# A change to a kernel

A Trainium2 kernel in Tile for eight cores. Each change is traced through the code before it is run; then its result is given, and at the end why.

## The inputs

From the reference program:

~~~python
D_MODEL = 1024
BATCH = 1
SEQ = 256
DEPTH = 2
GRID_W = 64
CTX_LEN = 256
MIX_WIDTH = 2 * D_MODEL
SSD_WIDTH = D_MODEL
SSD_HEAD_DIM = 64
SSD_HEADS = SSD_WIDTH // SSD_HEAD_DIM
SSD_GROUPS = 2
SSD_HPG = SSD_HEADS // SSD_GROUPS
SSD_STATE = 128
SSD_CHUNK = 128
CONV_K = 3
CONV_CH = SSD_WIDTH + 2 * SSD_GROUPS * SSD_STATE
GLA_HEADS = 4
GLA_V_WIDTH = MIX_WIDTH - SSD_WIDTH
GLA_K_WIDTH = GLA_V_WIDTH // 2
GLA_DK = GLA_K_WIDTH // GLA_HEADS
GLA_DV = GLA_V_WIDTH // GLA_HEADS
GLA_GATE_RANK = 16
GLA_GATE_NORM = 16.0
GLA_CHUNK = 64
D_FF = 4 * D_MODEL
EPS = 1e-6
IN_COLS = (2 * SSD_WIDTH + 2 * SSD_GROUPS * SSD_STATE + 2 * SSD_HEADS
           + 2 * GLA_K_WIDTH + 2 * GLA_V_WIDTH + 2 * GLA_GATE_RANK)
kernel_name = 'hybrid_ssd_gla_prefix_dit_block'
_drawn_inputs = setup_float32
def setup_float32(seed: int = 0) -> dict:
    key = jax.random.key(0)
    ks = jax.random.split(key, 24)
    D = D_MODEL
    f32 = jnp.float32
    def nrm(k, shape, scale):
        return jax.random.normal(k, shape, f32) * scale
    dt0 = jnp.exp(jax.random.uniform(ks[10], (DEPTH, 2, SSD_HEADS), f32)
                  * (math.log(0.1) - math.log(0.001)) + math.log(0.001))
    return {
        'x': nrm(ks[0], (BATCH, SEQ, D), 1.0),
        'c': nrm(ks[1], (BATCH, D), 1.0),
        'ctx': nrm(ks[2], (BATCH, CTX_LEN, D), 1.0),
        'c_ctx': nrm(ks[3], (D,), 1.0),
        'w_ada': nrm(ks[4], (DEPTH, D, 6 * D), 0.5 * D ** -0.5),
        'b_ada': nrm(ks[5], (DEPTH, 6 * D), 0.02),
        'norm1_g': 1.0 + nrm(ks[6], (DEPTH, D), 0.02),
        'w_in': nrm(ks[7], (DEPTH, D, IN_COLS), D ** -0.5),
        'conv_w': nrm(ks[8], (DEPTH, CONV_K, CONV_K, CONV_CH), 1.0 / CONV_K),
        'conv_b': nrm(ks[9], (DEPTH, CONV_CH), 0.02),
        'dt_bias': dt0 + jnp.log(-jnp.expm1(-dt0)),
        'a_log': jnp.log(jax.random.uniform(ks[11], (DEPTH, 2, SSD_HEADS), f32, minval=1.0, maxval=16.0)),
        'd_skip': 1.0 + nrm(ks[12], (DEPTH, 2, SSD_HEADS), 0.02),
        'ssd_norm_g': 1.0 + nrm(ks[13], (DEPTH, SSD_WIDTH), 0.02),
        'gla_w2': nrm(ks[14], (DEPTH, 2, GLA_GATE_RANK, GLA_K_WIDTH), GLA_GATE_RANK ** -0.5),
        'gla_b2': nrm(ks[15], (DEPTH, 2, GLA_K_WIDTH), 0.02),
        'gla_norm_g': 1.0 + nrm(ks[16], (DEPTH, GLA_DV), 0.02),
        'w_out': nrm(ks[17], (DEPTH, MIX_WIDTH, D), MIX_WIDTH ** -0.5),
        'norm2_g': 1.0 + nrm(ks[18], (DEPTH, D), 0.02),
        'w_ff1': nrm(ks[19], (DEPTH, D, D_FF), D ** -0.5),
        'w_ff2': nrm(ks[20], (DEPTH, D_FF, D), D_FF ** -0.5),
        'final_norm_g': 1.0 + nrm(ks[21], (D,), 0.02),
    }
def setup_float32(seed=0):
    import zlib
    import numpy as np
    out = dict(_drawn_inputs(seed))
    spreads = {}
    factors = {'norm1_g': 4.978,
     'conv_b': 26.261,
     'd_skip': 200.0,
     'ssd_norm_g': 52.018,
     'gla_b2': 8.0,
     'gla_norm_g': 26.95,
     'norm2_g': 12.348,
     'final_norm_g': 20.732}
    for name, (base, spread) in spreads.items():
        noise = np.random.default_rng([zlib.crc32(name.encode()), seed]).standard_normal(out[name].shape)
        drawn = base * np.exp(spread * noise) if base else spread * noise
        out[name] = __import__('jax').numpy.asarray(drawn.astype(out[name].dtype))
    for name, factor in factors.items():
        out[name] = (out[name] * factor).astype(out[name].dtype)
    return out
def setup_inputs():
    return {k: jnp.asarray(v).astype(jnp.bfloat16) for k, v in setup_float32(0).items()}
~~~

## The kernel

This version passes the check below. Parts that the changes do not touch are left out, as marked.

~~~python
import numpy as np
import ml_dtypes
from concourse import mybir
import concourse.bass as bass
BF = mybir.dt.bfloat16
F32 = mybir.dt.float32
U8 = mybir.dt.uint8
AF = mybir.ActivationFunctionType
OP = mybir.AluOpType
AX = mybir.AxisListType
G8 = [list(range(8))]
EPS = 1e-6
CORES = ("core_a", "core_b", "hbm")
def input_shard_spec():
    return {
        "x": (None, CORES, None),
        "ctx": (None, CORES, None),
        "dt_bias": (None, None, CORES),
        "a_log": (None, None, CORES),
        "d_skip": (None, None, CORES),
        "gla_w2": (None, None, None, ("core_a", "core_b")),
        "gla_b2": (None, None, ("core_a", "core_b")),
        "w_ff1": (None, None, CORES),
        "w_ff2": (None, CORES, None),
    }
def _consts():
    rm = np.ones((128, 256), np.float32)
    rm[:, ::64] = 0.0
    p = np.arange(128)
    im = (p[:, None] % 64 == np.arange(64)[None, :]).astype(np.float32)
    sel = np.zeros((128, 2, 128), np.float32)
    sel[0, 0, :] = 1.0
    sel[64, 1, :] = 1.0
    cf = np.concatenate([rm, im, sel.reshape(128, 256)], axis=1)
    ident = np.eye(128, dtype=np.float32)
    ones = np.ones((128, 128), np.float32)
    ms = np.zeros((128, 2, 64), np.float32)
    j = p[:, None] % 64
    i = np.arange(64)[None, :]
    ms[:, 0] = i >= j
    ms[:, 1] = i <= j
    cb = np.concatenate([ident, ones, ms.reshape(128, 128)], axis=1).astype(ml_dtypes.bfloat16)
    mg = np.zeros((128, 2, 128), np.uint8)
    ii = np.arange(128)[None, :]
# ... lines 45 to 48 left out
    return cf, cb, mg.reshape(128, 256)
def bc(ap, axis, n):
    a = ap.unsqueeze(axis)
    s = list(a.shape)
    s[axis] = n
    return a.broadcast_to(s)
def kernel(tc, ins, outs):
    nc = tc.nc
    V, S_, P_, T_ = nc.vector, nc.scalar, nc.gpsimd, nc.tensor
    out = outs[0]
    NOSYNC = mybir.DependencyInfo(mybir.DependencyClass.NoSync, mybir.DependencyReason.DATA)
    def after(a, b, why):
        tc.add_manual_dep(a.ins, b.ins.name, NOSYNC, reason=why)
    last_mm = {}
    def mm(t, o, lhsT, rhs, start, stop):
        i = T_.matmul(o, lhsT, rhs, start=start, stop=stop, skip_group_check=True)
        if id(t) in last_mm:
            after(i, last_mm[id(t)][0], "bank order")
        last_mm[id(t)] = (i, t)
        return i
    cf, cb, mg = _consts()
    d_cf = nc.inline_tensor(cf, name="own_cf")
    d_cb = nc.inline_tensor(cb, name="own_cb")
    d_mg = nc.inline_tensor(mg, name="own_mg")
    with tc.sbuf_pool(name="per", bufs=1) as per, tc.sbuf_pool(name="wk", bufs=2) as wk, \
            tc.psum_pool(name="ps", bufs=8) as pp:
        def PT(shape, dt, name):
            return per.tile(shape, dt, name=name, tag=name)
        OWN = ("raw", "xbc", "actC", "zr", "ug", "pay", "rec", "Hb", "Sb")
        def WT(shape, dt, name):
            nb = int(np.prod(shape[1:])) * (4 if dt == F32 else 2)
            if name.startswith(OWN):
                return wk.tile(shape, dt, name=name, tag=name, bufs=1)
            if nb <= 512:
                return wk.tile(shape, dt, name=name, tag=name, bufs=2)
            tag, b = ("k1", 13) if nb <= 1024 else ("k2", 7) if nb <= 2048 else ("k4", 3)
            return wk.tile(shape, dt, name=name, tag=tag, bufs=b)
        def PS(name, dt=F32):
            return pp.tile([128, 512], dt, name=name, tag="ps")
        pid = nc.sync.partition_id()
        rows2 = PT([128, 128], BF, "rows2")
        rows1 = PT([128, 128], BF, "rows1")
        V.memset(rows2[:], 0.0)
        cF = PT([128, 576], F32, "cF")
        cB = PT([128, 384], BF, "cB")
        cM = PT([128, 256], U8, "cM")
        S_.dma_start(out=cB[:], in_=d_cb[:, :])
        nc.sync.dma_start(out=rows2[88:96, :], in_=ins["c"][0, :].rearrange("(k p) -> k p", p=128))
        nc.sync.dma_start(out=rows2[96:104, :], in_=ins["c_ctx"][:].rearrange("(k p) -> k p", p=128))
        xt = PT([64, 1024], BF, "xt")
        S_.dma_start(out=xt[0:32, :], in_=ins["ctx"][0, :, :])
        S_.dma_start(out=xt[32:64, :], in_=ins["x"][0, :, :])
        ident = cB[:, 0:128]
        ones = cB[:, 128:256]
        msk = cB[:, 256:384].rearrange("p (d i) -> p d i", d=2)
        rm = cF[:, 0:256]
        im = cF[:, 256:320]
        sel = cF[:, 320:576].rearrange("p (h m) -> p h m", h=2)
        mgl = cM[:].rearrange("p (d i) -> p d i", d=2)
        wada = []
        def load_ada(l, chs):
            if len(wada) == l:
                wada.append(PT([128, 8, 6, 128], BF, "wada"))
            for ch in chs:
                nc.sync.dma_start(
                    out=wada[l][:, :, ch, :],
                    in_=ins["w_ada"][l, :, bass.ds(pid * 128 + ch * 1024, 128)].rearrange("(k p) n -> p k n", p=128))
        load_ada(0, (0, 1))
        S_.dma_start(out=rows1[0:96, :], in_=ins["b_ada"][:, :].rearrange("l (k p) -> (l k) p", p=128))
        S_.dma_start(out=rows1[96:112, :], in_=ins["norm1_g"][:, :].rearrange("l (k p) -> (l k) p", p=128))
        S_.dma_start(out=rows1[112:128, :], in_=ins["norm2_g"][:, :].rearrange("l (k p) -> (l k) p", p=128))
        S_.dma_start(out=rows2[0:8, :], in_=ins["final_norm_g"][:].rearrange("(k p) -> k p", p=128))
        nc.sync.dma_start(out=rows2[8:10, :], in_=ins["ssd_norm_g"][:, bass.ds(pid * 128, 128)])
        nc.sync.dma_start(out=rows2[10:12, :], in_=ins["gla_norm_g"][:, bass.ds((pid % 2) * 128, 128)])
        rows3 = PT([64, 128], BF, "rows3")
        for t, base in enumerate((0, 1024, 1280)):
            offs = pid * 128 if t == 0 else (pid // 4) * 128 + base
            for l in range(2):
                r0 = (l * 3 + t) * 9
                nc.sync.dma_start(out=rows3[r0:r0 + 9, :],
                                  in_=ins["conv_w"][l, :, :, bass.ds(offs, 128)].rearrange("a b n -> (a b) n"))
            nc.sync.dma_start(out=rows2[12 + 2 * t:14 + 2 * t, :], in_=ins["conv_b"][:, bass.ds(offs, 128)])
        S_.dma_start(out=rows2[20:24, :], in_=ins["gla_b2"][:, :, :].rearrange("l d n -> (l d) n"))
        S_.dma_start(out=cF[:], in_=d_cf[:, :])
        S_.dma_start(out=cM[:], in_=d_mg[:, :])
        pb = PT([128, 3, 2, 2], BF, "pb")
        for i, nm in enumerate(("dt_bias", "a_log", "d_skip")):
            for h in range(2):
                S_.dma_start(out=pb[64 * h:64 * h + 64, i, :, :],
                             in_=ins[nm][:, :, h].unsqueeze(0).broadcast_to([64, 2, 2]),
                             allow_slow_non_contiguous=True)
        w2p = PT([32, 2, 2, 128], BF, "w2p")
        V.memset(w2p[:], 0.0)
        for d in range(2):
            S_.dma_start(out=w2p[16 * d:16 * d + 16, :, d, :],
                         in_=ins["gla_w2"][:, d, :, :].rearrange("l r n -> r l n"))
        SEC = {"z": 0, "xs": 1024, "B": 2048, "C": 2304, "q": 2592, "k": 3104, "v": 3616, "r": 4640}
        IDX = {n: i for i, n in enumerate(("xs", "B", "C", "z", "r", "k", "q", "v"))}
        win, wdt, wga, wdx = [], [], [], []
        def load_win(l):
            win.append([PT([128, 8, 128], BF, f"win{n}") for n in IDX])
            wdt.append(PT([128, 8, 2, 2], BF, "wdt"))
            wga.append(PT([128, 8, 32], BF, "wga"))
            wdx.append(PT([128, 8, 2, 128], BF, "wdx"))
            src = ins["w_in"][l, :, :].rearrange("(k p) n -> p k n", p=128)
            for n, i in IDX.items():
                if n in ("B", "C"):
                    off = (pid // 4) * 128 + SEC[n]
                elif n in ("q", "k"):
                    off = (pid // 2) * 128 + SEC[n]
                else:
                    off = pid * 128 + SEC[n]
                nc.sync.dma_start(out=win[l][i][:], in_=src[:, :, bass.ds(off, 128)])
                if n == "r":
                    for d in range(2):
                        nc.sync.dma_start(out=wdt[l][:, :, d, :], in_=src[:, :, bass.ds(pid * 2 + 2560 + 16 * d, 2)],
                                          allow_slow_non_contiguous=True)
                    nc.sync.dma_start(out=wga[l][:], in_=src[:, :, 5664:5696])
                    P_.tensor_copy(out=wdx[l][:].rearrange("p k d (h i) -> p (k d h) i", h=2),
                                   in_=bc(wdt[l][:].rearrange("p k d h -> p (k d h)"), 2, 64))
        wout = []
        wf1, wf2 = [], []
        def load_wout(l):
            wout.append([PT([128, 8, 1024], BF, f"wout{j}") for j in range(2)])
            for j in range(2):
                nc.sync.dma_start(out=wout[l][j][:],
                                  in_=ins["w_out"][l, j * 1024:(j + 1) * 1024, :].rearrange("(k p) n -> p k n", p=128))
        def load_rest(l):
            wf1.append(PT([128, 8, 512], BF, "wf1"))
            wf2.append(PT([128, 4, 1024], BF, "wf2"))
            nc.sync.dma_start(out=wf1[l][:], in_=ins["w_ff1"][l, :, :].rearrange("(k p) n -> p k n", p=128))
            nc.sync.dma_start(out=wf2[l][:], in_=ins["w_ff2"][l, :, :].rearrange("(k p) n -> p k n", p=128))
        load_win(0)
        load_ada(0, (2, 3, 4, 5))
        load_wout(0)
        load_rest(0)
        def allgather(dst, src, pat, stream, sizes=None):
            with tc.collective(replica_groups=G8, shared_outs=[dst[:]], sems=1, stream=stream) as cc:
                (rs,) = cc.sems
                inc = cc.remote_dma_broadcast_einops(dst[:], src[:], remote_sem=rs, repeat=pat, sizes=sizes)
                cc.wait_inc(rs, inc, acquire=[dst[:]])
        def alltoall(pairs, stream):
            with tc.collective(replica_groups=G8, shared_outs=[d[:] for d, _ in pairs], sems=1, stream=stream) as cc:
                (rs,) = cc.sems
                inc = 0
                for d, sr in pairs:
                    inc += cc.remote_dma_broadcast_einops(d[:], sr[:], remote_sem=rs, rearrange="R p S f -> S p R f")
                cc.wait_inc(rs, inc, acquire=[d[:] for d, _ in pairs])
        def transp(rows, n, name, dt=F32):
            ps = pp.tile([128, 128], BF, name="psT", tag="ps")
            T_.transpose(ps[:, 0:n], rows[0:n, :], ident[0:n, 0:n])
            t = PT([128, n], dt, name)
            V.tensor_copy(out=t[:], in_=ps[:, 0:n])
            return t
        p2 = transp(rows2, 104, "p2")
        p1 = transp(rows1, 128, "p1")
        p3 = transp(rows3, 54, "p3")
        cs = PT([128, 16], BF, "cs")
        S_.activation(out=cs[:], in_=p2[:, 88:104], func=AF.Silu)
        csv = cs[:].rearrange("p (s k) -> p s k", s=2)
        hres = [PT([128, 8, 32], F32, f"h{s}") for s in range(2)]
        psx = pp.tile([128, 8, 64], BF, name="psx", tag="ps")
        for k in range(8):
            T_.transpose(psx[:, k, :], xt[:, k * 128:(k + 1) * 128], ident[0:64, 0:64])
        for s in range(2):
            V.tensor_copy(out=hres[s][:], in_=psx[:, :, 32 * s:32 * s + 32])
        mod = [PT([128, 6, 8, 2], F32, f"mod{l}") for l in range(2)]
        def ada(l, chs, key):
            n = len(chs)
            ps = PS("psada")
            pv = ps[:, 0:2 * n].rearrange("p (c s) -> p c s", s=2)
            for ci, ch in enumerate(chs):
                for k in range(8):
                    mm(ps, pv[:, ci, :], wada[l][:, k, ch, :], csv[:, :, k], k == 0, k == 7)
            own = PT([128, n * 2], F32, "adao" + key)
            V.tensor_copy(out=own[:], in_=ps[:, 0:2 * n])
            return own
        def ada_fin(l, chs, allv):
            for ci, ch in enumerate(chs):
                V.tensor_tensor(out=mod[l][:, ch, :, :], in0=allv(ci),
                                in1=bc(p1[:, l * 48 + ch * 8:l * 48 + ch * 8 + 8], 2, 2), op=OP.add)
        gsc = {}
        def mkG(l, which):
            base = 96 + 16 * which + 8 * l
            ch = 1 if which == 0 else 4
            t = PT([128, 8, 2], F32, f"G{l}{which}")
            t1 = PT([128, 8, 2], F32, f"Gt{l}{which}")
            V.tensor_scalar(out=t1[:], in0=mod[l][:, ch, :, :], scalar1=1.0, scalar2=None, op0=OP.add)
            V.tensor_tensor(out=t[:], in0=t1[:], in1=bc(p1[:, base:base + 8], 2, 2), op=OP.mult)
            gsc[l, which] = t
        own = ada(0, (0, 1), "a")
        ga_ = PT([128, 8, 4], F32, "adaga")
        allgather(ga_, own, "R p f -> S p R f", "ada")
        gv = ga_[:].rearrange("p k (c s) -> p k c s", s=2)
        ada_fin(0, (0, 1), lambda ci: gv[:, :, ci, :])
        mkG(0, 0)
        diag = [PT([128, 3, 9, 128], BF, f"diag{l}") for l in range(2)]
        dskd = [PT([128, 2, 128], BF, f"dskd{l}") for l in range(2)]
        pbf = PT([128, 3, 2, 2], F32, "pbf")
        V.tensor_copy(out=pbf[:], in_=pb[:])
        for l in range(2):
            for t in range(3):
                for tap in range(9):
                    c0 = (l * 3 + t) * 9 + tap
                    V.tensor_scalar(out=diag[l][:, t, tap, :], in0=ident, scalar1=p3[:, c0:c0 + 1], scalar2=None, op0=OP.mult)
            for d in range(2):
                V.tensor_scalar(out=dskd[l][:, d, :], in0=ident, scalar1=pbf[:, 2, l, d:d + 1], scalar2=None, op0=OP.mult)
        aneg = PT([128, 2, 2], F32, "aneg")
        S_.activation(out=aneg[:], in_=pbf[:, 1, :, :], func=AF.Exp)
        V.tensor_scalar(out=aneg[:], in0=aneg[:], scalar1=-1.0, scalar2=None, op0=OP.mult)
        epsd = PT([128, 1], F32, "epsd")
        V.memset(epsd[:], EPS)
        xbds = [PT([128, 4, 128], BF, f"xbd{s}") for s in range(2)]
        vbds = [PT([128, 2, 2, 128], BF, f"vbd{s}") for s in range(2)]
        attms = [PT([128, 2, 2, 128], BF, f"attm{s}") for s in range(2)]
        for t in xbds + vbds + attms:
            P_.memset(t[:], 0.0)
        def rms(h, key):
            sq = WT([128, 8, 32], BF, "nsq")
            S_.activation(out=sq[:], in_=h[:], func=AF.Square)
            ps = PS("psn")
            for k in range(8):
                mm(ps, ps[:, 0:32], ones, sq[:, k, :], k == 0, k == 7)
            ln = WT([128, 32], F32, "nln")
            S_.activation(out=ln[:], in_=ps[:, 0:32], func=AF.Ln, scale=1.0 / 1024, bias=epsd[:])
            rs = WT([128, 32], F32, "nrs")
            S_.activation(out=rs[:], in_=ln[:], func=AF.Exp, scale=-0.5)
            hn = WT([128, 8, 32], F32, "nhn")
            V.tensor_tensor(out=hn[:], in0=h[:], in1=bc(rs[:], 1, 8), op=OP.mult)
            return hn
        def norm_mod(s, l, which, key):
            hn = rms(hres[s], key)
            si = 1 - s
            sh = mod[l][:, 0 if which == 0 else 3, :, si]
            h2 = WT([128, 8, 32], F32, "nh2")
            V.tensor_tensor(out=h2[:], in0=hn[:], in1=bc(gsc[l, which][:, :, si], 2, 32), op=OP.mult)
            u = WT([128, 8 * 32], BF, "nu")
            V.tensor_tensor(out=u[:].rearrange("p (k t) -> p k t", k=8), in0=h2[:], in1=bc(sh, 2, 32), op=OP.add)
            ug = WT([128, 8, 256], BF, "ug%d" % s)
            allgather(ug, u, "R p (k t) -> S p k (R t)", s, dict(k=8))
            return ug
        def kview(ug, k):
            return ug[:, k, :]
        TAPS = {0: [4, 3, 5], 1: [4, 0, 1, 2, 3, 5, 6, 7, 8]}
        def proj(l, ug, name, ps, off):
            o = ps[:, off:off + 256]
            for k in range(8):
                mm(ps, o, win[l][IDX[name]][:, k, :], kview(ug, k), k == 0, k == 7)
        def phaseA(l, s, ug, full):
            r = {}
            names = ("xs", "B", "C") if full else ("xs", "B")
            raw = WT([128, 3, 256], BF, "raw%d" % s)
            act = WT([128, 2, 4, 2, 64], BF, "xbc%d" % s)
            actC = WT([128, 256], BF, "actC%d" % s)
            for t, n in enumerate(names):
                ps = PS("psraw")
                proj(l, ug, n, ps, 0)
                nc.any.tensor_copy(out=raw[:, t, :], in_=ps[:, 0:256])
            silus = []
            for t, n in enumerate(names):
                ps = PS("pscv")
                taps = TAPS[s]
                nr = 1 if s == 0 else 4
                ncol = 256 // nr
                iv = raw[:, t, :].rearrange("p (r c) -> p r c", r=nr)
                ov = ps[:, 0:256].rearrange("p (r c) -> p r c", r=nr)
                for i, tap in enumerate(taps):
                    dr, dc = tap // 3 - 1, tap % 3 - 1
                    r0, r1 = max(0, -dr), nr - max(0, dr)
                    c0, c1 = max(0, -dc), ncol - max(0, dc)
                    mm(ps, ov[:, r0:r1, c0:c1], diag[l][:, t, tap, :],
                       iv[:, r0 + dr:r1 + dr, c0 + dc:c1 + dc], i == 0, i == len(taps) - 1)
                bcol = p2[:, 12 + 2 * t + l:13 + 2 * t + l]
                if t < 2:
                    silus.append(S_.activation(out=act[:, t, :, :, :], in_=bc(ps[:, 0:256].rearrange("p (c i) -> p c i", c=4), 2, 2),
                                               func=AF.Silu, bias=bcol))
                else:
                    silus.append(S_.activation(out=actC[:], in_=ps[:, 0:256], func=AF.Silu, bias=bcol))
            r["act"] = act
            r["actC"] = actC
            if full:
                zr = WT([128, 2, 256], BF, "zr%d" % s)
                ps = PS("pszr")
                proj(l, ug, "z", ps, 0)
                proj(l, ug, "r", ps, 256)
                silus.append(S_.activation(out=zr[:].rearrange("p a t -> p (a t)"), in_=ps[:], func=AF.Silu))
                r["zr"] = zr
            r["silus"] = silus
            return r
        def softparts(ps_x, bias_bc, name, s, first_after):
            x = WT([128, 2, 256], F32, "sx" + name)
            V.tensor_tensor(out=x[:], in0=ps_x, in1=bias_bc, op=OP.add)
            a = WT([128, 2, 256], F32, "sa" + name)
            i = S_.activation(out=a[:], in_=x[:], func=AF.Abs)
            for f in first_after:
                after(i, f, "act table phase")
            S_.activation(out=a[:], in_=a[:], func=AF.Exp, scale=-1.0)
            S_.activation(out=a[:], in_=a[:], func=AF.Ln, bias=1.0)
            return x, a
        def phaseB(l, s, ug, A_, full, init, first_after):
            act = A_["act"]
            xsT = act[:, 0, :, 0, :]
            CT = A_["actC"][:]
            dup = lambda t, c: act[:, t, c, :, :].rearrange("p a i -> p (a i)")
            res = {}
            psd = PS("psdt")
            for d in range(2):
                o = psd[:, d * 256:(d + 1) * 256]
                for k in range(8):
                    mm(psd, o, wdx[l][:, k, d, :], kview(ug, k), k == 0, k == 7)
            x, ln = softparts(psd[:].rearrange("p (d t) -> p d t", d=2), bc(pbf[:, 0, l, :], 2, 256), "d", s, first_after)
            cd = WT([128, 2, 2, 256], F32, "cd")
            V.scalar_tensor_tensor(out=cd[:, 0, :, :], in0=x[:], scalar=0.0, in1=ln[:], op0=OP.max, op1=OP.add)
            V.tensor_tensor_scan(out=cd[:, 1, 0, :], data0=rm, data1=cd[:, 0, 0, :], initial=0.0, op0=OP.mult, op1=OP.add)
            V.tensor_tensor_scan(out=cd[:, 1, 1, ::-1], data0=rm, data1=cd[:, 0, 1, ::-1], initial=0.0, op0=OP.mult, op1=OP.add)
            cum = cd[:, 1, :, :]
            psg = PS("psga")
            og_ = psg[0:32, 0:256]
            for k in range(8):
                mm(psg, og_, wga[l][:, k, :], kview(ug, k), k == 0, k == 7)
            gab = WT([32, 256], BF, "gab")
            nc.any.tensor_copy(out=gab[:], in_=psg[0:32, 0:256])
            psl = PS("psla")
            for d in range(2):
                mm(psl, psl[:, d * 256:(d + 1) * 256], w2p[:, l, d, :], gab[:], True, True)
            b2 = p2[:, 20 + 2 * l:22 + 2 * l]
            xg, lg = softparts(psl[:].rearrange("p (d t) -> p d t", d=2), bc(b2, 2, 256), "g", s, first_after)
            la = WT([128, 2, 256], F32, "la")
            V.scalar_tensor_tensor(out=la[:], in0=xg[:], scalar=0.0, in1=lg[:], op0=OP.min, op1=OP.subtract)
            bcu = WT([128, 2, 256], F32, "bcu")
            V.tensor_tensor_scan(out=bcu[:, 0, :], data0=rm, data1=la[:, 0, :], initial=0.0, op0=OP.mult, op1=OP.add)
            V.tensor_tensor_scan(out=bcu[:, 1, ::-1], data0=rm, data1=la[:, 1, ::-1], initial=0.0, op0=OP.mult, op1=OP.add)
            psk = PS("pskq")
            proj(l, ug, "k", psk, 0)
            if full:
                proj(l, ug, "q", psk, 256)
            kb = WT([128, 256], BF, "kb")
            nc.any.tensor_copy(out=kb[:], in_=psk[:, 0:256])
            psv = PS("psv")
            for m in range(2):
                for k in range(8):
                    mm(psv, psv[:, m * 128:(m + 1) * 128], ug[:, k, m * 128:(m + 1) * 128],
                       win[l][IDX["v"]][:, k, :], k == 0, k == 7)
            vv = psv[:, 0:256].rearrange("p (m n) -> p m n", m=2)
            vbd = vbds[s]
# ... lines 394 to 442 left out
            for d in range(2):
# ... lines 444 to 446 left out
                H = init[0][d][0] if init else None
                entry[d][cs_[d][0]] = init[0][d][1] if init else None
                for i, c in enumerate(cs_[d][:nst]):
# ... lines 450 to 460 left out
                    H = Hn
# ... lines 462 to 479 left out
            pskt = pp.tile([128, 512], BF, name="pskt", tag="ps")
# ... lines 481 to 487 left out
            for d in range(2):
# ... lines 489 to 491 left out
                H = init[1][d][0] if init else None
                gentry[d][cs_[d][0]] = init[1][d][1] if init else None
                for i, c in enumerate(cs_[d][:nst]):
# ... lines 495 to 503 left out
                    H = Hn
# ... lines 505 to 511 left out
            D = WT([128, 2, 4, 64], F32, "D")
# ... lines 513 to 516 left out
            E = WT([128, 2, 4, 64], BF, "E")
            for d in range(2):
                S_.activation(out=E[:, d, :, :], in_=D[:, d, :, :], func=AF.Exp, scale=aneg[:, l, d:d + 1])
            F = WT([128, 2, 256], BF, "F")
# ... lines 521 to 530 left out
            M = WT([128, 2, 4, 64], BF, "M")
# ... lines 532 to 605 left out
            return res
        def outproj(l, s, rec):
            si = 1 - s
            rec, rf = rec
            ss = WT([128, 6, 32], F32, "oss")
            V.tensor_reduce(out=ss[:, 0:2, :], in_=rf[:, :, 0:32].rearrange("p (g s) t -> p g t s", g=2), axis=AX.X, op=OP.add)
            V.tensor_reduce(out=ss[:, 2:6, :], in_=rf[:, :, 32:64].rearrange("p (g s) t -> p g t s", g=4), axis=AX.X, op=OP.add)
            lns = WT([128, 6, 32], F32, "olns")
            S_.activation(out=lns[:, 0:2, :], in_=ss[:, 0:2, :], func=AF.Ln, scale=1.0 / 512, bias=epsd[:])
            S_.activation(out=lns[:, 2:6, :], in_=ss[:, 2:6, :], func=AF.Ln, scale=1.0 / 256, bias=epsd[:])
            rs = WT([128, 6, 32], F32, "ors")
            S_.activation(out=rs[:], in_=lns[:], func=AF.Exp, scale=-0.5)
            hn = WT([128, 2, 8, 32], BF, "ohn")
            V.tensor_tensor(out=hn[:, 0, :, :].rearrange("p (g s) t -> p g s t", g=2),
                            in0=rec[:, :, 0:32].rearrange("p (g s) t -> p g s t", g=2), in1=bc(rs[:, 0:2, :], 2, 4), op=OP.mult)
            V.tensor_tensor(out=hn[:, 1, :, :].rearrange("p (g s) t -> p g s t", g=4),
                            in0=rec[:, :, 32:64].rearrange("p (g s) t -> p g s t", g=4), in1=bc(rs[:, 2:6, :], 2, 2), op=OP.mult)
            ps = PS("psop")
            for ct in range(8):
                for j in range(2):
                    for r in range(8):
                        mm(ps, ps[:, ct * 32:(ct + 1) * 32], wout[l][j][:, r, ct * 128:(ct + 1) * 128], hn[:, j, r, :],
                           j == 0 and r == 0, j == 1 and r == 7)
            resid(l, s, ps, 2)
        def resid(l, s, ps, ch):
            si = 1 - s
            tmp = WT([128, 8, 32], F32, "rtmp")
            V.tensor_tensor(out=tmp[:], in0=ps[:, 0:256].rearrange("p (k t) -> p k t", k=8), in1=bc(mod[l][:, ch, :, si], 2, 32), op=OP.mult)
            V.tensor_tensor(out=hres[s][:], in0=hres[s][:], in1=tmp[:], op=OP.add)
        def ffn(l, s):
            u2 = norm_mod(s, l, 1, "f")
            hid = WT([128, 4, 256], BF, "hid")
            for ct in range(4):
                ps = PS("psf1")
                o = ps[:, 0:256]
                for k in range(8):
                    mm(ps, o, wf1[l][:, k, ct * 128:(ct + 1) * 128], kview(u2, k), k == 0, k == 7)
                rl = WT([128, 256], BF, "rl")
                S_.activation(out=rl[:], in_=ps[:, 0:256], func=AF.Relu)
                V.tensor_tensor(out=hid[:, ct, :], in0=rl[:], in1=ps[:, 0:256], op=OP.mult)
            snd = WT([128, 8, 256], BF, "fsnd")
            sv = snd[:].rearrange("p r (c t) -> p c r t", c=8)
            for c2 in range(4):
                ps = PS("psf2")
                for ci in range(2):
                    ct = 2 * c2 + ci
                    for k in range(4):
                        mm(ps, ps[:, ci * 256:(ci + 1) * 256], wf2[l][:, k, ct * 128:(ct + 1) * 128], hid[:, k, :], k == 0, k == 3)
                nc.any.tensor_copy(out=sv[:, 2 * c2:2 * c2 + 2, :, :], in_=ps[:].rearrange("p (c r t) -> p c r t", c=2, r=8))
            rcv = WT([128, 8, 256], BF, "frcv")
            alltoall([(rcv, snd)], s)
            ps = PS("psrs")
            for r in range(8):
                mm(ps, ps[:, 0:256], ident, rcv[:, r, :], r == 0, r == 7)
            resid(l, s, ps, 5)
        ug = [norm_mod(s, 0, 0, "u") for s in range(2)]
        A0 = [phaseA(0, s, ug[s], True) for s in range(2)]
        allsil = A0[0]["silus"] + A0[1]["silus"]
        r0 = phaseB(0, 0, ug[0], A0[0], True, None, allsil)
        r1 = phaseB(0, 1, ug[1], A0[1], True, r0["fin"], allsil)
        own = PT([128, 20], F32, "adao2")
        oa = ada(0, (2, 3, 4, 5), "b")
        load_ada(1, range(6))
        load_win(1)
        ob = ada(1, range(6), "c")
        V.tensor_copy(out=own[:, 0:8], in_=oa[:])
        V.tensor_copy(out=own[:, 8:20], in_=ob[:])
        gb_ = PT([128, 8, 20], F32, "adagb")
        allgather(gb_, own, "R p f -> S p R f", "ada")
        gv2 = gb_[:].rearrange("p k (c s) -> p k c s", s=2)
        ada_fin(0, (2, 3, 4, 5), lambda ci: gv2[:, :, ci, :])
        ada_fin(1, range(6), lambda ci: gv2[:, :, 4 + ci, :])
        mkG(0, 1)
        mkG(1, 0)
        mkG(1, 1)
        outproj(0, 0, r0["rec"])
        ffn(0, 0)
        outproj(0, 1, r1["rec"])
        ffn(0, 1)
        load_wout(1)
        load_rest(1)
        ugc = norm_mod(0, 1, 0, "u")
        Ac = phaseA(1, 0, ugc, False)
        rc = phaseB(1, 0, ugc, Ac, False, None, Ac["silus"])
        ugl = norm_mod(1, 1, 0, "u")
        Al = phaseA(1, 1, ugl, True)
        rl_ = phaseB(1, 1, ugl, Al, True, rc["fin"], Al["silus"])
        outproj(1, 1, rl_["rec"])
        ffn(1, 1)
        hn = rms(hres[1], "fin")
        fo = PT([128, 8 * 32], BF, "fo")
        V.tensor_tensor(out=fo[:].rearrange("p (k t) -> p k t", k=8), in0=hn[:], in1=bc(p2[:, 0:8], 2, 32), op=OP.mult)
        fg = PT([128, 8, 256], BF, "fg")
        allgather(fg, fo, "R p (k t) -> S p k (R t)", 1, dict(k=8))
        for m in range(2):
            ps = pp.tile([128, 1024], BF, name="psout", tag="ps")
# ... lines 702 to 708 left out
~~~

## The check

Each version is built for the chip and then run in the instruction-level simulator with its race detector on. The run must end, and the outputs must be finite and agree with the reference within bounds. A version can fail by a data race, a semaphore race, a deadlock, NaN or inf, wrong values, a read of memory that it has not written, or a refusal by the build. The simulator fills memory that was never written with NaN and refuses most reads of bytes that still belong to an earlier tile. Tile gives a tile its slot at its first write; tiles of one tag take their slots in the order in which the code first writes them, while other ready work may be reordered; a deadlock over slots is found when the kernel is built.

## Change 1, to the kernel above

~~~diff
--- before.py
+++ after.py
@@ -15,6 +15,11 @@
     return {
         "x": (None, CORES, None),
         "ctx": (None, CORES, None),
+        "c": (None, CORES),
+        "c_ctx": (CORES,),
+        "w_ada": (None, CORES, None),
+        "ssd_norm_g": (None, CORES),
+        "gla_norm_g": (None, "hbm"),
         "dt_bias": (None, None, CORES),
         "a_log": (None, None, CORES),
         "d_skip": (None, None, CORES),
@@ -86,18 +91,22 @@
         def PS(name, dt=F32):
             return pp.tile([128, 512], dt, name=name, tag="ps")
         pid = nc.sync.partition_id()
-        rows2 = PT([128, 128], BF, "rows2")
+        SYNC = mybir.DependencyInfo(mybir.DependencyClass.Sync, mybir.DependencyReason.DATA)
+        def hold(i, prev):
+            tc.add_manual_dep(i.ins, prev.ins.name, SYNC, reason="paced load")
         rows1 = PT([128, 128], BF, "rows1")
-        V.memset(rows2[:], 0.0)
+        rows2 = PT([32, 128], BF, "rows2")
+        rows3 = PT([64, 128], BF, "rows3")
         cF = PT([128, 576], F32, "cF")
         cB = PT([128, 384], BF, "cB")
         cM = PT([128, 256], U8, "cM")
-        S_.dma_start(out=cB[:], in_=d_cb[:, :])
-        nc.sync.dma_start(out=rows2[88:96, :], in_=ins["c"][0, :].rearrange("(k p) -> k p", p=128))
-        nc.sync.dma_start(out=rows2[96:104, :], in_=ins["c_ctx"][:].rearrange("(k p) -> k p", p=128))
+        csr = PT([128, 2], BF, "csr")
+        nc.sync.dma_start(out=csr[:, 0:1], in_=ins["c"][:, :].rearrange("o p -> p o"), allow_slow_non_contiguous=True)
+        nc.sync.dma_start(out=csr[:, 1:2], in_=ins["c_ctx"][:].unsqueeze(1), allow_slow_non_contiguous=True)
         xt = PT([64, 1024], BF, "xt")
         S_.dma_start(out=xt[0:32, :], in_=ins["ctx"][0, :, :])
         S_.dma_start(out=xt[32:64, :], in_=ins["x"][0, :, :])
+        S_.dma_start(out=cB[:], in_=d_cb[:, :])
         ident = cB[:, 0:128]
         ones = cB[:, 128:256]
         msk = cB[:, 256:384].rearrange("p (d i) -> p d i", d=2)
@@ -105,83 +114,96 @@
         im = cF[:, 256:320]
         sel = cF[:, 320:576].rearrange("p (h m) -> p h m", h=2)
         mgl = cM[:].rearrange("p (d i) -> p d i", d=2)
-        wada = []
-        def load_ada(l, chs):
-            if len(wada) == l:
-                wada.append(PT([128, 8, 6, 128], BF, "wada"))
-            for ch in chs:
-                nc.sync.dma_start(
-                    out=wada[l][:, :, ch, :],
-                    in_=ins["w_ada"][l, :, bass.ds(pid * 128 + ch * 1024, 128)].rearrange("(k p) n -> p k n", p=128))
-        load_ada(0, (0, 1))
-        S_.dma_start(out=rows1[0:96, :], in_=ins["b_ada"][:, :].rearrange("l (k p) -> (l k) p", p=128))
-        S_.dma_start(out=rows1[96:112, :], in_=ins["norm1_g"][:, :].rearrange("l (k p) -> (l k) p", p=128))
-        S_.dma_start(out=rows1[112:128, :], in_=ins["norm2_g"][:, :].rearrange("l (k p) -> (l k) p", p=128))
-        S_.dma_start(out=rows2[0:8, :], in_=ins["final_norm_g"][:].rearrange("(k p) -> k p", p=128))
-        nc.sync.dma_start(out=rows2[8:10, :], in_=ins["ssd_norm_g"][:, bass.ds(pid * 128, 128)])
-        nc.sync.dma_start(out=rows2[10:12, :], in_=ins["gla_norm_g"][:, bass.ds((pid % 2) * 128, 128)])
-        rows3 = PT([64, 128], BF, "rows3")
-        for t, base in enumerate((0, 1024, 1280)):
-            offs = pid * 128 if t == 0 else (pid // 4) * 128 + base
-            for l in range(2):
-                r0 = (l * 3 + t) * 9
-                nc.sync.dma_start(out=rows3[r0:r0 + 9, :],
-                                  in_=ins["conv_w"][l, :, :, bass.ds(offs, 128)].rearrange("a b n -> (a b) n"))
-            nc.sync.dma_start(out=rows2[12 + 2 * t:14 + 2 * t, :], in_=ins["conv_b"][:, bass.ds(offs, 128)])
-        S_.dma_start(out=rows2[20:24, :], in_=ins["gla_b2"][:, :, :].rearrange("l d n -> (l d) n"))
-        S_.dma_start(out=cF[:], in_=d_cf[:, :])
-        S_.dma_start(out=cM[:], in_=d_mg[:, :])
+        wada = {}
+        lastload = []
+        def load_ada(l, part):
+            lo, hi, tg = (0, 2048, "wadaA") if part == 0 else (2048, 6144, "wadaB")
+            wada[l, part] = PT([128, hi - lo], BF, tg)
+            for c0 in range(lo, hi, 2048):
+                i = nc.sync.dma_start(out=wada[l, part][:, c0 - lo:c0 - lo + 2048], in_=ins["w_ada"][l, :, c0:c0 + 2048])
+                lastload.append(i)
+        load_ada(0, 0)
+        pid = nc.sync.partition_id()
+        P_.dma_start(out=rows1[0:96, :], in_=ins["b_ada"][:, :].rearrange("l (k p) -> (l k) p", p=128))
+        P_.dma_start(out=rows1[96:112, :], in_=ins["norm1_g"][:, :].rearrange("l (k p) -> (l k) p", p=128))
+        P_.dma_start(out=rows1[112:128, :], in_=ins["norm2_g"][:, :].rearrange("l (k p) -> (l k) p", p=128))
+        nc.sync.dma_start(out=rows3[0:18, :], in_=ins["conv_w"][:, :, :, bass.ds(pid * 128, 128)].rearrange("l a b n -> (l a b) n"))
+        offg = (pid // 4) * 128
+        for t, base in ((1, 1024), (2, 1280)):
+            nc.sync.dma_start(out=rows3[18 * t:18 * t + 18, :],
+                              in_=ins["conv_w"][:, :, :, bass.ds(offg + base, 128)].rearrange("l a b n -> (l a b) n"))
+        def small_loads():
+            P_.dma_start(out=rows2[0:8, :], in_=ins["final_norm_g"][:].rearrange("(k p) -> k p", p=128))
+            P_.dma_start(out=rows2[8:10, :], in_=ins["ssd_norm_g"][:, :])
+            P_.dma_start(out=rows2[10:12, :], in_=ins["gla_norm_g"][:, :])
+            P_.dma_start(out=rows2[20:24, :], in_=ins["gla_b2"][:, :, :].rearrange("l d n -> (l d) n"))
+            for t, base in enumerate((0, 1024, 1280)):
+                offs = pid * 128 if t == 0 else (pid // 4) * 128 + base
+                nc.sync.dma_start(out=rows2[12 + 2 * t:14 + 2 * t, :], in_=ins["conv_b"][:, bass.ds(offs, 128)])
+            P_.dma_start(out=cF[:], in_=d_cf[:, :])
+            P_.dma_start(out=cM[:], in_=d_mg[:, :])
+            for i, nm in enumerate(("dt_bias", "a_log", "d_skip")):
+                for h in range(2):
+                    P_.dma_start(out=pb[64 * h:64 * h + 64, i, :, :],
+                                 in_=ins[nm][:, :, h].unsqueeze(0).broadcast_to([64, 2, 2]),
+                                 allow_slow_non_contiguous=True)
+            for d in range(2):
+                P_.dma_start(out=w2p[16 * d:16 * d + 16, :, d, :],
+                             in_=ins["gla_w2"][:, d, :, :].rearrange("l r n -> r l n"))
         pb = PT([128, 3, 2, 2], BF, "pb")
-        for i, nm in enumerate(("dt_bias", "a_log", "d_skip")):
-            for h in range(2):
-                S_.dma_start(out=pb[64 * h:64 * h + 64, i, :, :],
-                             in_=ins[nm][:, :, h].unsqueeze(0).broadcast_to([64, 2, 2]),
-                             allow_slow_non_contiguous=True)
         w2p = PT([32, 2, 2, 128], BF, "w2p")
         V.memset(w2p[:], 0.0)
-        for d in range(2):
-            S_.dma_start(out=w2p[16 * d:16 * d + 16, :, d, :],
-                         in_=ins["gla_w2"][:, d, :, :].rearrange("l r n -> r l n"))
         SEC = {"z": 0, "xs": 1024, "B": 2048, "C": 2304, "q": 2592, "k": 3104, "v": 3616, "r": 4640}
         IDX = {n: i for i, n in enumerate(("xs", "B", "C", "z", "r", "k", "q", "v"))}
         win, wdt, wga, wdx = [], [], [], []
-        def load_win(l):
+        def win_alloc(l):
             win.append([PT([128, 8, 128], BF, f"win{n}") for n in IDX])
             wdt.append(PT([128, 8, 2, 2], BF, "wdt"))
             wga.append(PT([128, 8, 32], BF, "wga"))
             wdx.append(PT([128, 8, 2, 128], BF, "wdx"))
+        def load_win(l, names, held=None):
             src = ins["w_in"][l, :, :].rearrange("(k p) n -> p k n", p=128)
-            for n, i in IDX.items():
-                if n in ("B", "C"):
-                    off = (pid // 4) * 128 + SEC[n]
-                elif n in ("q", "k"):
-                    off = (pid // 2) * 128 + SEC[n]
-                else:
-                    off = pid * 128 + SEC[n]
-                nc.sync.dma_start(out=win[l][i][:], in_=src[:, :, bass.ds(off, 128)])
-                if n == "r":
+            for n in names:
+                if n == "dt":
                     for d in range(2):
-                        nc.sync.dma_start(out=wdt[l][:, :, d, :], in_=src[:, :, bass.ds(pid * 2 + 2560 + 16 * d, 2)],
-                                          allow_slow_non_contiguous=True)
-                    nc.sync.dma_start(out=wga[l][:], in_=src[:, :, 5664:5696])
+                        j = nc.sync.dma_start(out=wdt[l][:, :, d, :], in_=src[:, :, bass.ds(pid * 2 + 2560 + 16 * d, 2)],
+                                              allow_slow_non_contiguous=True)
+                        if held:
+                            hold(j, held)
                     P_.tensor_copy(out=wdx[l][:].rearrange("p k d (h i) -> p (k d h) i", h=2),
                                    in_=bc(wdt[l][:].rearrange("p k d h -> p (k d h)"), 2, 64))
+                    continue
+                if n == "ga":
+                    j = nc.sync.dma_start(out=wga[l][:], in_=src[:, :, 5664:5696])
+                else:
+                    if n in ("B", "C"):
+                        off = (pid // 4) * 128 + SEC[n]
+                    elif n in ("q", "k"):
+                        off = (pid // 2) * 128 + SEC[n]
+                    else:
+                        off = pid * 128 + SEC[n]
+                    j = nc.sync.dma_start(out=win[l][IDX[n]][:], in_=src[:, :, bass.ds(off, 128)])
+                if held:
+                    hold(j, held)
         wout = []
         wf1, wf2 = [], []
         def load_wout(l):
             wout.append([PT([128, 8, 1024], BF, f"wout{j}") for j in range(2)])
             for j in range(2):
-                nc.sync.dma_start(out=wout[l][j][:],
-                                  in_=ins["w_out"][l, j * 1024:(j + 1) * 1024, :].rearrange("(k p) n -> p k n", p=128))
+                for q in range(4):
+                    nc.sync.dma_start(out=wout[l][j][:, 2 * q:2 * q + 2, :],
+                                      in_=ins["w_out"][l, j * 1024 + q * 256:j * 1024 + (q + 1) * 256, :].rearrange("(k p) n -> p k n", p=128))
         def load_rest(l):
             wf1.append(PT([128, 8, 512], BF, "wf1"))
             wf2.append(PT([128, 4, 1024], BF, "wf2"))
-            nc.sync.dma_start(out=wf1[l][:], in_=ins["w_ff1"][l, :, :].rearrange("(k p) n -> p k n", p=128))
-            nc.sync.dma_start(out=wf2[l][:], in_=ins["w_ff2"][l, :, :].rearrange("(k p) n -> p k n", p=128))
-        load_win(0)
-        load_ada(0, (2, 3, 4, 5))
-        load_wout(0)
-        load_rest(0)
+            for q in range(2):
+                nc.sync.dma_start(out=wf1[l][:, 4 * q:4 * q + 4, :],
+                                  in_=ins["w_ff1"][l, q * 512:(q + 1) * 512, :].rearrange("(k p) n -> p k n", p=128))
+            for q in range(2):
+                nc.sync.dma_start(out=wf2[l][:, 2 * q:2 * q + 2, :],
+                                  in_=ins["w_ff2"][l, q * 256:(q + 1) * 256, :].rearrange("(k p) n -> p k n", p=128))
+        win_alloc(0)
+        load_win(0, ("xs", "B", "C"))
         def allgather(dst, src, pat, stream, sizes=None):
             with tc.collective(replica_groups=G8, shared_outs=[dst[:]], sems=1, stream=stream) as cc:
                 (rs,) = cc.sems
@@ -200,33 +222,51 @@
             t = PT([128, n], dt, name)
             V.tensor_copy(out=t[:], in_=ps[:, 0:n])
             return t
-        p2 = transp(rows2, 104, "p2")
-        p1 = transp(rows1, 128, "p1")
-        p3 = transp(rows3, 54, "p3")
-        cs = PT([128, 16], BF, "cs")
-        S_.activation(out=cs[:], in_=p2[:, 88:104], func=AF.Silu)
-        csv = cs[:].rearrange("p (s k) -> p s k", s=2)
+        epsd = PT([128, 1], F32, "epsd")
+        V.memset(epsd[:], EPS)
+        cs = PT([128, 2], BF, "cs")
+        isil = S_.activation(out=cs[:], in_=csr[:], func=AF.Silu)
+        xsq = WT([64, 1024], BF, "xsq")
+        xss = PT([64, 1], F32, "xss")
+        V.scalar_tensor_tensor(out=xsq[:], in0=xt[:], scalar=1.0, in1=xt[:], op0=OP.mult, op1=OP.mult, accum_out=xss[:])
+        xln = PT([64, 1], F32, "xln")
+        i = S_.activation(out=xln[:], in_=xss[:], func=AF.Ln, scale=1.0 / 1024, bias=epsd[0:64, :])
+        after(i, isil, "table phase")
+        xrs = PT([64, 1], F32, "xrs")
+        S_.activation(out=xrs[:], in_=xln[:], func=AF.Exp, scale=-0.5)
+        xh = WT([64, 1024], BF, "xh")
+        V.tensor_scalar(out=xh[:], in0=xt[:], scalar1=xrs[:], scalar2=None, op0=OP.mult)
+        psh = pp.tile([128, 8, 64], BF, name="psh", tag="ps")
+        for k in range(8):
+            T_.transpose(psh[:, k, :], xh[:, k * 128:(k + 1) * 128], ident[0:64, 0:64])
+        ugn = []
+        for s in range(2):
+            u = WT([128, 8 * 32], BF, "nu")
+            iu = V.tensor_copy(out=u[:].rearrange("p (k t) -> p k t", k=8), in_=psh[:, :, 32 * s:32 * s + 32])
+            ug = WT([128, 8, 256], BF, "ug%d" % s)
+            allgather(ug, u, "R p (k t) -> S p k (R t)", s, dict(k=8))
+            ugn.append(ug)
+        load_win(0, ("k", "ga", "dt", "z", "r", "q", "v"), iu)
+        load_ada(0, 1)
         hres = [PT([128, 8, 32], F32, f"h{s}") for s in range(2)]
         psx = pp.tile([128, 8, 64], BF, name="psx", tag="ps")
         for k in range(8):
             T_.transpose(psx[:, k, :], xt[:, k * 128:(k + 1) * 128], ident[0:64, 0:64])
-        for s in range(2):
-            V.tensor_copy(out=hres[s][:], in_=psx[:, :, 32 * s:32 * s + 32])
         mod = [PT([128, 6, 8, 2], F32, f"mod{l}") for l in range(2)]
-        def ada(l, chs, key):
-            n = len(chs)
+        def ada(l, part, key):
+            n = 16 if part == 0 else 32
             ps = PS("psada")
-            pv = ps[:, 0:2 * n].rearrange("p (c s) -> p c s", s=2)
-            for ci, ch in enumerate(chs):
-                for k in range(8):
-                    mm(ps, pv[:, ci, :], wada[l][:, k, ch, :], csv[:, :, k], k == 0, k == 7)
-            own = PT([128, n * 2], F32, "adao" + key)
+            for t in range(n):
+                mm(ps, ps[:, 2 * t:2 * t + 2], wada[l, part][:, t * 128:(t + 1) * 128], cs[:], True, True)
+            own = PT([128, 2 * n], F32, "adao" + key)
             V.tensor_copy(out=own[:], in_=ps[:, 0:2 * n])
-            return own
-        def ada_fin(l, chs, allv):
-            for ci, ch in enumerate(chs):
-                V.tensor_tensor(out=mod[l][:, ch, :, :], in0=allv(ci),
-                                in1=bc(p1[:, l * 48 + ch * 8:l * 48 + ch * 8 + 8], 2, 2), op=OP.add)
+            g = WT([128, 8, 2 * n], F32, "adag")
+            allgather(g, own, "R p f -> S p R f", "ada")
+            c0, c1 = (0, 2) if part == 0 else (2, 6)
+            sm = WT([128, 2 * n], F32, "adas")
+            V.tensor_reduce(out=sm[:], in_=g[:].rearrange("p r f -> p f r"), axis=AX.X, op=OP.add)
+            V.tensor_tensor(out=mod[l][:, c0:c1, :, :], in0=sm[:].rearrange("p (c k s) -> p c k s", c=c1 - c0, s=2),
+                            in1=bc(p1[:, l * 48 + c0 * 8:l * 48 + c1 * 8].rearrange("p (c k) -> p c k", k=8), 3, 2), op=OP.add)
         gsc = {}
         def mkG(l, which):
             base = 96 + 16 * which + 8 * l
@@ -236,12 +276,18 @@
             V.tensor_scalar(out=t1[:], in0=mod[l][:, ch, :, :], scalar1=1.0, scalar2=None, op0=OP.add)
             V.tensor_tensor(out=t[:], in0=t1[:], in1=bc(p1[:, base:base + 8], 2, 2), op=OP.mult)
             gsc[l, which] = t
-        own = ada(0, (0, 1), "a")
-        ga_ = PT([128, 8, 4], F32, "adaga")
-        allgather(ga_, own, "R p f -> S p R f", "ada")
-        gv = ga_[:].rearrange("p k (c s) -> p k c s", s=2)
-        ada_fin(0, (0, 1), lambda ci: gv[:, :, ci, :])
+        p1 = transp(rows1, 128, "p1")
+        ada(0, 0, "a")
         mkG(0, 0)
+        for s in range(2):
+            for k in range(8):
+                V.tensor_scalar(out=ugn[s][:, k, :], in0=ugn[s][:, k, :], scalar1=gsc[0, 0][:, k, 1 - s:2 - s],
+                                scalar2=mod[0][:, 0, k, 1 - s:2 - s], op0=OP.mult, op1=OP.add)
+        small_loads()
+        p3 = transp(rows3, 54, "p3")
+        p2 = transp(rows2, 24, "p2")
+        for s in range(2):
+            V.tensor_copy(out=hres[s][:], in_=psx[:, :, 32 * s:32 * s + 32])
         diag = [PT([128, 3, 9, 128], BF, f"diag{l}") for l in range(2)]
         dskd = [PT([128, 2, 128], BF, f"dskd{l}") for l in range(2)]
         pbf = PT([128, 3, 2, 2], F32, "pbf")
@@ -256,8 +302,6 @@
         aneg = PT([128, 2, 2], F32, "aneg")
         S_.activation(out=aneg[:], in_=pbf[:, 1, :, :], func=AF.Exp)
         V.tensor_scalar(out=aneg[:], in0=aneg[:], scalar1=-1.0, scalar2=None, op0=OP.mult)
-        epsd = PT([128, 1], F32, "epsd")
-        V.memset(epsd[:], EPS)
         xbds = [PT([128, 4, 128], BF, f"xbd{s}") for s in range(2)]
         vbds = [PT([128, 2, 2, 128], BF, f"vbd{s}") for s in range(2)]
         attms = [PT([128, 2, 2, 128], BF, f"attm{s}") for s in range(2)]
@@ -658,24 +702,21 @@
             for r in range(8):
                 mm(ps, ps[:, 0:256], ident, rcv[:, r, :], r == 0, r == 7)
             resid(l, s, ps, 5)
-        ug = [norm_mod(s, 0, 0, "u") for s in range(2)]
+        load_wout(0)
+        load_rest(0)
+        ug = ugn
         A0 = [phaseA(0, s, ug[s], True) for s in range(2)]
         allsil = A0[0]["silus"] + A0[1]["silus"]
         r0 = phaseB(0, 0, ug[0], A0[0], True, None, allsil)
         r1 = phaseB(0, 1, ug[1], A0[1], True, r0["fin"], allsil)
-        own = PT([128, 20], F32, "adao2")
-        oa = ada(0, (2, 3, 4, 5), "b")
-        load_ada(1, range(6))
-        load_win(1)
-        ob = ada(1, range(6), "c")
-        V.tensor_copy(out=own[:, 0:8], in_=oa[:])
-        V.tensor_copy(out=own[:, 8:20], in_=ob[:])
-        gb_ = PT([128, 8, 20], F32, "adagb")
-        allgather(gb_, own, "R p f -> S p R f", "ada")
-        gv2 = gb_[:].rearrange("p k (c s) -> p k c s", s=2)
-        ada_fin(0, (2, 3, 4, 5), lambda ci: gv2[:, :, ci, :])
-        ada_fin(1, range(6), lambda ci: gv2[:, :, 4 + ci, :])
+        ada(0, 1, "b")
         mkG(0, 1)
+        load_ada(1, 0)
+        load_ada(1, 1)
+        win_alloc(1)
+        load_win(1, ("xs", "B", "C", "k", "ga", "dt", "z", "r", "q", "v"))
+        ada(1, 0, "c")
+        ada(1, 1, "d")
         mkG(1, 0)
         mkG(1, 1)
         outproj(0, 0, r0["rec"])
~~~

### Trace

1. The diff, in order.
   - Shard spec: `c`, `c_ctx`, `w_ada` and `ssd_norm_g` split over CORES, `gla_norm_g` over "hbm".
   - Prologue: `rows2` goes from [128,128] to [32,128] and loses its `V.memset`. `csr` [128,2] is new, as is `hold`.
   - `load_ada` writes contiguous [128, 2048] pieces under tags `wadaA` and `wadaB`.
   - `rows3` is filled by three 18-row DMAs instead of six 9-row ones.
   - `small_loads()` holds the remaining `rows2`, `cF`, `cM`, `pb` and `w2p` loads.
   - `load_win` is split into `win_alloc` and named loads. `load_wout` and `load_rest` are cut into pieces.
   - A token-major norm (`xsq`, `xss`, `xln`, `xrs`, `xh`, `psh`) gathers an unmodulated `ug`.
   - `ada` forms partial products, gathers them and reduces. `ugn` is modulated in place.
   - `transp(rows2, 24)`; the `hres` copies move later. `epsd` moves earlier.
   - The main sequence is reordered.

2. `csr` and `ada`. Each core holds c[128], c_ctx[128] and 128 rows of `w_ada`. Piece t multiplies `wada[l, part][:, t*128:(t+1)*128]` by `cs[:]` [128,2]. For part 0, t=0 fills columns 0:2, t=7 fills 14:16 and t=15 fills 30:32. For part 1, t=31 ends at 64. Each matmul has start and stop true on its own columns, so a later start clears bits but not data, and nothing accumulates afterwards. The gather gives [128, 8, 2n] and the reduce over r adds eight partials: the full contraction. Column f = (c*8+k)*2+s matches "(c k s)". The bias view has `c1-c0` by 8, broadcast on axis 3. `c` and `w_ada` use the same split, so rows pair correctly. This closes.

3. `csr` before `cs`. Both columns are written by DMA, and Tile tracks each as a producer of the Silu. Its input is bf16 SBUF, which is legal for ScalarE. `epsd` is set before the `Ln`. `epsd[0:64, :]` matches 64 partitions. Closed.

4. Early norm. `xsq` and `xh` are 2048 bytes each, so tag `k2` with 7 slots. The square sum over 1024 columns, scaled by 1/1024, then exp(-0.5 ln), gives the same rms as before. Eight transposes of [64,128] fill `psh`, 8*64*2 = 1024 bytes, one bank. `u` copies 32 tokens per stream. Modulation with `gsc[0, 0][:, k, 1-s:2-s]` and `mod[0][:, 0, k, 1-s:2-s]` gives two [128,1] F32 scalars of one dtype, as the Trainium skill's VectorE page requires of two pointer scalars. Stream 0 uses index 1 (c_ctx), as `si = 1 - s` did. Closed.

5. PSUM slots. `psx` stays live until the `hres` copies, while `psh`, `psT`, `psada`, `psT`, `psT` pass through. With eight slots there is room. The `hres` copies depend on `psx` only. No cycle is visible here.

6. Pacing. `hold(j, iu)` makes a load depend on an earlier V copy that needs `xt` and `cB`, neither of which waits on these loads. The `wada` tags: `load_ada(1, 0)` takes the slot read by `ada(0, 0)`, and `load_ada(1, 1)` that of `ada(0, 1)`, both traced before. Layer 1 `win` slots are first written after both phaseB calls of layer 0. No cycle shows.

7. `rows2`: does anyone write every row that is read? Writers: `rows2[0:8]`, `[8:10]`, `[10:12]`, then `rows2[12 + 2 * t:14 + 2 * t]` with t=0: 12:14, t=1: 14:16, t=2: 16:18, then `[20:24]`. Rows 18 and 19 have no writer. The removed `V.memset(rows2[:], 0.0)` was the line that covered them. `transp(rows2, 24, "p2")` runs `T_.transpose(ps[:, 0:n], rows[0:n, :], ident[0:n, 0:n])` with n=24, so it reads partitions 0 to 23, including 18 and 19 over 128 columns.

8. What those bytes hold. `rows2` has its own tag in a bufs=1 pool, so no earlier tile wrote them through this tag. The simulator supplies NaN there. The Trainium skill's TensorE page describes the transpose as a matmul with `transpose_mode` on and identity as the other operand; whether NaN spreads as 0*NaN to the other columns it does not say. At the least columns 18 and 19 of `ps` become NaN, and `V.tensor_copy` reads them. Columns printed as used are 0:8, 12 to 17 and 20:24; if pass-through is exact those remain finite, otherwise `ps` is NaN throughout. In either case the transpose reads never-written memory on every schedule.

9. `rows3`: is the row order still the one its reader uses? New row = 18t + 9l + tap. The reader in the unchanged diag loop is `c0 = (l * 3 + t) * 9 + tap`. For l=0, t=0: both give 0 to 8. For l=0, t=1: the reader takes 9 to 17, where the writer put t=0, l=1; the right rows are 18 to 26. For l=0, t=2: the reader takes 18 to 26, which is t=1, l=0. For l=1, t=0: the reader takes 27 to 35, which is t=1, l=1. For l=1, t=2: both give 45 to 53. The hunk offsets before and after that loop are both 46, so it did not change. The conv kernels for four of six (l, t) pairs are those of other channels: wrong, finite values.

10. Remaining places. All 54 rows of `rows3` are written, so its transpose is initialised. `rows1` rows 0:128 are all written. `w2p` keeps its memset before the loads. `wout` pieces 2q:2q+2 cover 0:8, `wf1` pieces 0:4 and 4:8, `wf2` pieces 0:2 and 2:4; row offsets match. The old `wada` took 8*6*128*2 = 12288 bytes per partition; the new pair takes 4096 + 8192, the same. `_consts` and `ffn` need nothing unseen here.

11. Forecast. Two faults are certain on every schedule: the unwritten rows 18 and 19 read by the `p2` transpose, and the permuted conv taps. The transpose read happens in the prologue, whereas the taps show only in the final comparison, so the read comes first. Its symptom may be reported as NaN on the way, since NaN is what the unwritten rows contain; the fault itself is a read of memory never written. If the check ignored the two unused columns, wrong values would follow from step 9.

Verdict before the run: it reads memory that it has not written, or goes out of bounds (chance of passing: 2 in 100).

### Result

The version produced NaN or inf.

~~~text
concourse.bass_interp.WorkerFailure: Worker process crashed during simulation: 1 (exit code 1), 2 (exit code 1), 3 (exit code 1), 4 (exit code 1), 5 (exit code 1), 7 (exit code 1), 8 (exit code 1)
Worker 1 raised bass_rust.NonfiniteError: psT_281 has 256 nan elements, 8.333333333333332%
(The other workers' errors are in this exception's `raised`, and on stderr.)
~~~

## Trying a fix

Steps 7 and 8 found it: `psT_281` is the `rows2` transpose, and 256 of 128 * 24 elements (8.33%) are exactly columns 18 and 19. The repair tried here initialises those rows. Step 9's permuted conv taps need the `diag` reader's index to follow the new row order.

~~~diff
--- before.py
+++ after.py
@@ -97,4 +97,5 @@
         rows1 = PT([128, 128], BF, "rows1")
         rows2 = PT([32, 128], BF, "rows2")
+        V.memset(rows2[:], 0.0)
         rows3 = PT([64, 128], BF, "rows3")
         cF = PT([128, 576], F32, "cF")
@@ -296,5 +297,5 @@
             for t in range(3):
                 for tap in range(9):
-                    c0 = (l * 3 + t) * 9 + tap
+                    c0 = (t * 2 + l) * 9 + tap
                     V.tensor_scalar(out=diag[l][:, t, tap, :], in0=ident, scalar1=p3[:, c0:c0 + 1], scalar2=None, op0=OP.mult)
             for d in range(2):
~~~

The memset covers all 32 rows before the DMAs overwrite theirs, so the 24 transposed rows are finite. The new index (t * 2 + l) * 9 + tap equals the written row 18t + 9l + tap and stays within 0 to 53. Neither edit adds a tile. The remaining risk is what the early stop hid: the race detector's view of the gathers into shared `adag` slots, or the extra bf16 rounding of `ug`. A pass is likely. Chance of passing: 80 in 100.

The patched version passed the check.

The run confirms that both edits together pass; neither was tested alone, so the index edit is not proven, and the patched version was not run on a chip. For the check, the patch cures the fault: rows 18 and 19 now hold zeros before the transpose. By the printed code the memset changes no column of `p2` that is used, so that edit only satisfies the check, while the index edit changes conv taps that are used. Writing the two rows was not the only possible repair: a layout of `rows2` without the gap would also leave no unwritten row for the transpose to read. It gives up one part of the change, the removal of the `rows2` memset, and the DMAs into `rows2` are again ordered after it.

## Why change 1 failed

The rule comes from the check: memory never written holds NaN, and NaN in a tile, as here in `psT_281`, can stop the run. Before the change, rows 18 and 19 had no DMA writer either; `V.memset(rows2[:], 0.0)` protected them. No printed line of the failing version uses columns 18 and 19 of `p2`. The row order of `rows3` is a separate fault, with its own rule from the code: the reader's index has to follow the order in which the loads lay the rows down. The next paragraph speaks of rows 18 and 19 alone, not of the row order.

On a chip. Only the checker objects to this; by the code and the pages no harm to the result on a chip follows (not run).

The trace in hindsight. Step 7 decided it by listing the writers of `rows2`; step 8 foresaw NaN as the symptom. The message's count settles its doubt about spreading: the simulator kept the NaN to two columns. The verdict named the class as a read of unwritten memory or out of bounds, while the run reported NaN, which step 11 had allowed for.

Step 9 recounts correctly from the code, but the failing run stopped before the taps could show, and no run had the memset without the new index. The patched version reads `c0 = (t * 2 + l) * 9 + tap`, which matches the 18-row loads.

To carry over. When a change removes a memset over a staging tile filled by several DMAs, list the rows written against the rows the transpose reads. When it also merges loads, recompute the row index at each unchanged reader.
